# A change to a kernel

A Trainium2 kernel in raw Bass. Each change is traced through the code before it is run; then its result is given, and at the end why.

## The inputs

From the reference program:

~~~python
D_MODEL = 1024
BATCH = 1
SEQ = 256
DEPTH = 1
DEC_BATCH = 8
DEC_SEQ = 1
PAST_LEN = 2048
PAGE_SIZE = 128
D_MIX = D_MODEL
CONV_CH = D_MIX // 2
CONV_WIDTH = 31
GDN_HEADS = 4
GDN_DK = 128
GDN_DV = 128
GDN_QK = GDN_HEADS * GDN_DK
GDN_V = GDN_HEADS * GDN_DV
QKV_CH = 2 * GDN_QK + GDN_V
SHORT_CONV = 4
GDN_CHUNK = 64
N_MEM = 256
X_HEADS = 4
X_HEAD_DIM = D_MODEL // X_HEADS
N_EXPERTS = 32
TOP_K = 4
D_EXPERT = D_MODEL
SWIGLU_LIMIT = 7.0
SWIGLU_ALPHA = 1.702
NORM_EPS = 1e-6
OFF_QKV = 2 * CONV_CH
OFF_Z = OFF_QKV + QKV_CH
OFF_A = OFF_Z + GDN_V
OFF_B = OFF_A + GDN_HEADS
P_IN = OFF_B + GDN_HEADS
kernel_name = 'hymba_conformer_gdn_moe_step'
~~~

The reference program's inputs, by name, type and shape:

~~~text
x_prompt: float32 [1, 256, 1024]
mem_prompt: float32 [1, 256, 1024]
x_sample: float32 [8, 1, 1024]
state_conformer_conv: float32 [1, 8, 30, 512]
state_gdn_conv: float32 [1, 8, 3, 1536]
state_gdn: float32 [1, 8, 4, 128, 128]
cache_mem_k: float32 [1, 8, 256, 4, 256]
cache_mem_v: float32 [1, 8, 256, 4, 256]
w_in: float32 [1, 1024, 3080]
b_glu: float32 [1, 1024]
w_dw: float32 [1, 31, 512]
b_dw: float32 [1, 512]
ln_g: float32 [1, 512]
ln_b: float32 [1, 512]
w_sc: float32 [1, 4, 1536]
a_log: float32 [1, 4]
dt_bias: float32 [1, 4]
g_onorm: float32 [1, 128]
w_out: float32 [1, 1024, 1024]
g_mix: float32 [1, 1024]
g_xattn: float32 [1, 1024]
g_mem: float32 [1, 1024]
w_xq: float32 [1, 1024, 1024]
w_mk: float32 [1, 1024, 1024]
w_mv: float32 [1, 1024, 1024]
w_xo: float32 [1, 1024, 1024]
g_moe: float32 [1, 1024]
w_router: float32 [1, 1024, 32]
b_router: float32 [1, 32]
w_gu: float32 [1, 32, 1024, 2048]
b_gu: float32 [1, 32, 2048]
w_dn: float32 [1, 32, 1024, 1024]
b_dn: float32 [1, 32, 1024]
g_final: float32 [1024]
~~~

## The kernel

This version passes the check below. Parts that the changes do not touch are left out, as marked.

~~~python
import math
from contextlib import ExitStack
import concourse.bass as bass
from concourse import mybir
ALU = mybir.AluOpType
ACT = mybir.ActivationFunctionType
AX = mybir.AxisListType
F32 = mybir.dt.float32
I32 = mybir.dt.int32
U32 = mybir.dt.uint32
P = 128
def pre_moe_jobs(levels, sample_groups):
    jobs = [("x_t", c) for c in range(6)] + [("gmix",), ("x_t", 6), ("x_t", 7), ("x_root",)]
    jobs += [("qkv", 0), ("param", 0), ("param", 1), ("short_hist",), ("ab",), ("qkv", 1), ("ab_t",)]
    jobs += [("qkv", 2), ("qkv", 3)] + [("conv_hist", j) for j in range(2)]
    for f in range(4, 9):
        jobs += [("qkv", f)]
        if f == 5:
            jobs += [("decay_small",)]
        if f == 6:
            jobs += [("tail_g", 0)]
        if f == 7:
            jobs += [("row_t",)]
    jobs += [("qkv", 9), ("qkv", 10), ("tail_g", 1), ("qkv", 11)]
    jobs += [("z", 0)] + [("l2", f) for f in (4, 5, 6, 7)] + [("tail_g", 2)]
    jobs += [("decay_row", 0), ("decay_row", 1), ("beta_row", 0), ("beta_row", 1)]
    jobs += [("l2", f) for f in (0, 1, 2, 3)] + [("z", 1), ("kk", 0), ("kk", 1), ("z", 2)]
    jobs += [("inv_t", 0, 0), ("inv_t", 0, 1)]
# ... lines 29 to 31 left out
    for lv in range(1, levels):
        jobs += turned[lv] + [("inv_x", lv, 0), ("inv_x", lv, 1)]
        jobs += solved[lv] + [("inv_d", lv, 0), ("inv_d", lv, 1)]
        if lv < levels - 1:
            jobs += merged[lv] + [("inv_t", lv, 0), ("inv_t", lv, 1)]
    jobs += [("s_rd",), ("w_neg",), ("v_new", 0), ("mem_t", 0), ("mem_t", 1), ("state", 0), ("o_t", 0), ("s_vrow",)]
    jobs += [("mem_t", 2), ("mem_t", 3), ("v_new", 1), ("mem_t", 4), ("mem_t", 5), ("state", 1), ("o_t", 1)]
    jobs += [("mem_t", 6), ("mem_t", 7), ("mk", 0)]
    jobs += [("s_outer", g) for g in range(sample_groups)]
    jobs += [("mk", 1), ("mk", 2)] + [("o_norm", h) for h in range(4)] + [("mk", 3), ("ln_mean",), ("mv", 0)]
    jobs += [("mk_t", j) for j in range(4)] + [("ln_var",), ("mv", 1)]
    jobs += [("w_out", d) for d in range(8)]
    jobs += [("q_s",), ("x_norm",)] + [("xq", d) for d in range(8)]
    for t in range(2):
        jobs += [("score", t, 0), ("score", t, 1)]
# ... lines 47 to 56 stand in the diff
    (x_prompt, mem_prompt, x_sample, st_conf, st_short, st_gdn, cache_k, cache_v, w_in, b_glu, w_dw, b_dw,
     ln_g, ln_b, w_sc, a_log, dt_bias, g_onorm, w_out, g_mix, g_xattn, g_mem, w_xq, w_mk, w_mv, w_xo, g_moe,
     w_router, b_router, w_gu, b_gu, w_dn, b_dn, g_final) = a
    (y_prompt, y_sample, o_conf_p, o_short_p, o_gdn_p, o_mem_k, o_mem_v, o_conf_s, o_short_s, o_gdn_s) = outs
    TP = x_prompt.shape[1]
    TS = x_sample.shape[0]
    T = TP + TS
    D = x_prompt.shape[2]
    KT = D // P
    NT = TP // P
    H = st_gdn.shape[2]
    BH = TS * H
    E = w_gu.shape[1]
# ... lines 70 to 73 left out
    QF = w_sc.shape[2] // P
# ... lines 75 to 77 left out
    XD = cache_k.shape[4]
# ... lines 79 to 86 left out
    ROWS = [(0, 0, P), (1, P, P), (2, TP, TS)]
    with ExitStack() as ctx:
# ... lines 89 to 92 left out
        def sem(name):
            if name not in sems:
                sems[name] = ctx.enter_context(nc.semaphore(name))
            return sems[name]
        banks = ctx.enter_context(nc.psum_tensor("banks", [P, 8 * 512], F32))
        bank = [banks[:, 512 * i:512 * (i + 1)] for i in range(8)]
# ... lines 99 to 102 left out
        def ps(key):
            return bank[job(key) % 8]
        def open_bank(pe, key):
            n = job(key)
            if n >= 8:
                pe.wait_ge(sem(f"drained{n % 8}"), n // 8)
# ... lines 109 to 111 left out
        def filled(ins, key):
            ins.then_inc(sem(f"filled{job(key) % 8}"), 1)
        def drained(ins, key):
            ins.then_inc(sem(f"drained{job(key) % 8}"), 1)
        first_banks = [job(("h_tok", i)) % 8 for i in (4, 5, 0, 1)]
        def wait_filled(eng, *key):
            eng.wait_ge(sem(f"filled{job(key) % 8}"), uses(key))
        def wait_drained(eng, *key):
            eng.wait_ge(sem(f"drained{job(key) % 8}"), uses(key))
        ring = sb("ring", [P, 12, 2048])
        region_m = sb("region_m", [P, 8192])
        region_p = sb("region_p", [P, 10560])
# ... lines 124 to 127 left out
        ident = sb("ident", [P, P])
        tri = sb("tri", [P, P])
        tri_strict = sb("tri_strict", [P, P])
        ones = sb("ones", [P, P])
# ... lines 132 to 134 left out
        xT = sb("xT", [P, KT, T])
        hT = sb("hT", [P, KT, T])
        mix = sb("mix", [P, KT, T])
# ... lines 138 to 141 left out
        wab = sb("wab", [P, KT, E])
        iota_s = wab.rearrange("p k n -> p (k n)")[:, 0:2 * SLOTS]
        own_slot = wab.rearrange("p k n -> p (k n)")[:, 2 * SLOTS:2 * SLOTS + E]
        wr = carve(late, 1576, KT * E, "p (k n) -> p k n", k=KT)
# ... lines 146 to 152 left out
        qkv = carve(region_p, 3204, QF * T, "p (f t) -> p f t", f=QF)
# ... lines 154 to 189 left out
        qT = carve(region_p, 0, KT * T, "p (c t) -> p c t", c=KT)
        oT = carve(region_p, 2112, KT * T, "p (c t) -> p c t", c=KT)
# ... lines 192 to 215 left out
        x3_sq = carve(region_p, 0, KT * T)
        x3_sq_long = carve(region_p, 0, KT * T + 32 - TS)
# ... lines 218 to 225 left out
        h_tok = carve(region_p, 0, 3 * D, "p (t d) -> p t d", t=3)
# ... lines 227 to 231 left out
        mask = carve(region_p, 3392, 3 * E, "p (t e) -> p t e", t=3)
# ... lines 233 to 241 left out
        hg_rows = carve(region_p, 4904, 512)
# ... lines 243 to 355 left out
        def _(sp):
# ... lines 357 to 387 left out
            for g, (_, w, c0) in enumerate(GROUPS):
# ... lines 389 to 412 left out
                if g:
                    sp.dma_start(wslot(g), cols(w, c0)).then_inc(sem(f"group{g % 4}"), 16)
# ... lines 415 to 434 left out
            for n in (4, 5, 6, 7):
                if n == 4:
                    wait_filled(sp, "s_attn", 1)
                elif n == 6:
                    for d in range(8):
                        wait_filled(sp, "attn", d)
# ... lines 441 to 443 left out
            wait_filled(sp, "s_attn_t")
# ... lines 445 to 448 left out
            wait_drained(sp, "logits_t")
            fetch(9)
            for i in range(6):
                wait_filled(sp, "h_tok", i)
# ... lines 453 to 487 left out
        def _(pool):
            pool.memset(ones[:, :], 1.0).then_inc(sem("ones_set"), 1)
# ... lines 490 to 553 left out
            for j in range(3):
                wait_drained(pool, "tail_g", j)
                c0 = j * 512
                pool.dma_start(o_short_p[0, 0, :, c0:c0 + 512], tail_g_rows[j][0:HS, :]).then_inc(sem("tails_out"), 16)
                pool.dma_start(o_short_s[0, :, HS - 1, c0:c0 + 512], tail_g_rows[j][HS:HS + TS, :]).then_inc(
# ... lines 559 to 582 left out
            for d in range(8):
                wait_drained(pool, "attn", d)
            wait_filled(pool, "s_attn", 1)
# ... lines 586 to 590 left out
        def _(pe):
            def project(key, g, f, src, width, ready=None):
                open_bank(pe, key)
                if key == ("qkv", 0):
                    pe.wait_ge(sem("group0a"), 16)
                else:
                    pe.wait_ge(sem(f"group{g % 4}"), 16 * (g // 4 + 1))
                w = wslot(g)
                for k in range(KT):
                    if ready is not None:
                        ready(k)
                    if key == ("qkv", 0) and k == 4:
                        pe.wait_ge(sem("group0"), 16)
                    m = pe.matmul(ps(key)[:, 0:width], w[:, k, f * P:(f + 1) * P], src[:, k, 0:width],
                                  start=(k == 0), stop=(k == KT - 1))
                filled(m, key)
            def token_sums(key, sq, s, copies):
                open_bank(pe, key)
                pe.wait_ge(sem(s), 1)
                for t in range(NT):
                    pe.matmul(ps(key)[:, 2 * t:2 * t + 2], sq[:, t * P:(t + 1) * P], ones[:, 0:2], start=True, stop=True)
                for j in range(copies):
                    m = pe.matmul(ps(key)[32 * j:32 * j + 32, 2 * NT:2 * NT + 2], sq[:, TP:TP + 32], ones[:, 0:2],
# ... lines 614 to 620 stand in the diff
                for t in range(NT):
                    pe.matmul(ps(key)[:, 2 * t:2 * t + 2], sq[:, c0 + t * P:c0 + (t + 1) * P], ones[:, 0:2],
# ... lines 623 to 629 stand in the diff
                pe.wait_ge(sem("ln_sum"), n)
                filled(pe.matmul(ps(key)[:, 0:T], ones[:, :], sig[:, 0, :], start=True, stop=True), key)
            def narrow(key, w, ready):
                open_bank(pe, key)
                for k in range(KT):
                    ready(k)
                    j = k % 4
                    m = pe.matmul(ps(key)[j * E:(j + 1) * E, 0:T], w[:, k, :], hT[:, k, :], start=(k < 4),
                                  stop=(k >= 4))
                filled(m, key)
            def fold_rows(key, src, n):
                open_bank(pe, key)
                wait_drained(pe, src)
                pe.wait_ge(sem("fold"), 1)
                for t, r0, m in ROWS:
                    ins = pe.matmul(ps(key)[0:m, n * t:n * t + n], folded[:, r0:r0 + m], fold[:, 0:n], start=True,
# ... lines 646 to 652 stand in the diff
                              ones[:, :].unsqueeze(1).to_broadcast([P, r, P]), start=True, stop=True)
            pe.wait_ge(sem("ones_set"), 1)
            for key in sorted(JOB, key=JOB.get):
                kind = key[0]
# ... lines 657 to 659 left out
                if kind == "gmix":
# ... lines 661 to 663 left out
                    filled(pe.transpose(ps(key)[:, 0:8], rows[0:8, 0, :], ident[0:8, 0:8]), key)
                elif kind == "param":
# ... lines 666 to 669 left out
                    filled(pe.transpose(ps(key)[:, 0:n], rows[0:n, key[1], :], ident[0:n, 0:n]), key)
                elif kind == "x_t":
# ... lines 672 to 675 left out
                    for t, r0, m in ROWS:
                        if c == 0:
                            pe.wait_ge(sem(("x0_in", "x1_in", "xs_in")[t]), 16)
                        ins = pe.transpose(ps(key)[:, r0:r0 + m], x_tok[0:m, t, c * P:(c + 1) * P], ident[0:m, 0:m])
                    filled(ins, key)
                elif kind == "x_root":
                    open_bank(pe, key)
                    pe.wait_ge(sem("x_rs"), 1)
                    for t, r0, m in ROWS:
                        ins = pe.matmul(ps(key)[:, r0:r0 + m], x_rs[0:m, t:t + 1].to_broadcast([m, P]),
                                        ident[0:m, 0:m], start=True, stop=True)
                    filled(ins, key)
                elif kind == "short_hist":
# ... lines 689 to 691 left out
                    for f in range(QF):
                        ins = pe.transpose(ps(key)[:, f * n:(f + 1) * n], short_rows[:, f * P:(f + 1) * P],
                                           ident[0:n, 0:n])
# ... lines 695 to 700 left out
                elif kind == "qkv":
                    project(key, key[1] // 4, key[1] % 4, hT, T, lambda k: pe.wait_ge(sem("h_mix"), k + 1))
                elif kind == "z":
                    project(key, 3, key[1], hT, T)
                elif kind == "glu_b":
                    project(key, 4, key[1], hT, T)
                elif kind == "glu_a":
                    project(key, 5, key[1], hT, T)
                elif kind == "decay_small":
# ... lines 710 to 713 left out
                    for c in range(NT):
                        ins = pe.matmul(ps(key)[:, 8 + 4 * c:12 + 4 * c], ones[:, :], g_log[:, c, :], start=True,
                                        stop=True)
                    filled(ins, key)
                elif kind in ("decay_row", "beta_row"):
# ... lines 719 to 721 left out
                    filled(pe.matmul(ps(key)[:, :], ones[32 * j:32 * j + 32, :],
                                     row_blocks[32 * j:32 * j + 32].rearrange("p h n -> p (h n)"), start=True,
                                     stop=True), key)
                elif kind == "row_t":
                    open_bank(pe, key)
                    pe.wait_ge(sem("row_pad"), 1)
                    filled(pe.transpose(ps(key)[:, 0:P], row_pad.rearrange("p j r -> p (j r)"), ident[:, :]), key)
                elif kind == "l2":
# ... lines 730 to 732 left out
                    filled(pe.matmul(ps(key)[:, 0:T], ones[:, :], mix_sq[:, f, :], start=True, stop=True), key)
                elif kind in ("v_tok", "k_tok"):
# ... lines 735 to 741 left out
                    for h in range(H):
                        ins = pe.transpose(ps(key)[:, h * P:(h + 1) * P], qkv[:, f0 + h, c * P:(c + 1) * P],
                                           ident[:, :])
# ... lines 745 to 856 left out
                elif kind in ("s_krow", "s_vrow"):
# ... lines 858 to 860 left out
                    filled(pe.transpose(ps(key)[:, 0:P], src.rearrange("p j r -> p (j r)"), ident[:, :]), key)
# ... lines 862 to 890 left out
                elif kind == "mem_t":
# ... lines 892 to 894 left out
                    for t in range(2):
                        ins = pe.transpose(ps(key)[:, t * P:(t + 1) * P], mem_tok[:, t, key[1] * P:(key[1] + 1) * P],
                                           ident[:, :])
                    filled(ins, key)
                elif kind in ("mk", "mv"):
# ... lines 900 to 903 left out
                    for k in range(KT):
                        wait_drained(pe, "mem_t", k)
                        ins = pe.matmul(ps(key)[:, :], memT[:, k, t * P:(t + 1) * P], wslot(g)[:, k, :],
                                        start=(k == 0), stop=(k == KT - 1))
                    filled(ins, key)
                elif kind == "mk_t":
# ... lines 910 to 912 left out
                    for u in range(2):
                        for t in range(2):
                            ct = 2 * key[1] + u
                            ins = pe.transpose(ps(key)[:, (2 * u + t) * P:(2 * u + t + 1) * P],
                                               mk_tok[:, t, ct * P:(ct + 1) * P], ident[:, :])
                    filled(ins, key)
                elif kind == "o_norm":
# ... lines 920 to 922 left out
                    filled(pe.matmul(ps(key)[:, 0:T], ones[:, :], mix[:, h, :], start=True, stop=True), key)
                elif kind == "conv_hist":
                    open_bank(pe, key)
                    pe.wait_ge(sem("conv_rows_in"), 16)
                    for u in range(2):
                        f = 2 * key[1] + u
                        for a2 in range(2):
                            c0 = (2 * u + a2) * 120
                            ins = pe.transpose(ps(key)[:, c0:c0 + 120], conv_rows[0:120, a2, f * P:(f + 1) * P],
                                               ident[0:120, 0:120])
                    filled(ins, key)
                elif kind == "tail_g":
                    open_bank(pe, key)
                    for u in range(4):
                        wait_drained(pe, "qkv", 4 * key[1] + u)
                        ins = pe.transpose(ps(key)[0:HS + TS, u * P:(u + 1) * P],
                                           u_raw[:, 4 * key[1] + u, TP:TP + HS + TS], ident[:, :])
                    filled(ins, key)
                elif kind == "tail_c":
# ... lines 942 to 944 left out
                    for f in range(CF):
                        ins = pe.transpose(ps(key)[0:HC + TS, f * P:(f + 1) * P], glu[:, f, TP:TP + HC + TS],
                                           ident[:, :])
# ... lines 948 to 952 left out
                elif kind == "w_out":
                    if key[1] == 0:
                        pe.wait_ge(sem("mix_conv"), CF)
                        pe.wait_ge(sem("mix_gdn"), 1)
                    project(key, 9 + key[1] // 4, key[1] % 4, mix, T)
# ... lines 958 to 964 stand in the diff
                        pe.wait_ge(sem(f"group{g % 4}"), 16 * (g // 4 + 1))
                    for k in range(KT):
                        pe.wait_ge(sem("h_xattn"), k + 1)
                        for h in range(XH):
                            c0 = (h % 2) * XD
                            ins = pe.matmul(ps(key)[32 * h:32 * h + TS, 0:XD], hT[:, k, TP:T],
                                            wslot(11 + h // 2)[:, k, c0:c0 + XD], start=(k == 0), stop=(k == KT - 1))
                    filled(ins, key)
                elif kind == "score":
                    t, hp = key[1:]
                    open_bank(pe, key)
                    for j in range(4):
                        wait_drained(pe, "mk_t", j)
                        wait_drained(pe, "xq", 4 * hp + j)
                    for u in range(2):
                        h = 2 * hp + u
                        for dd in range(2):
                            ins = pe.matmul(ps(key)[:, u * NMEM:(u + 1) * NMEM], qT[:, 2 * h + dd, t * P:(t + 1) * P],
                                            mkT[:, 2 * h + dd, :], start=(dd == 0), stop=(dd == 1))
                    filled(ins, key)
                elif kind == "prob_t":
# ... lines 986 to 988 left out
                    for u in range(2):
                        for m in range(2):
                            ins = pe.transpose(ps(key)[:, (2 * u + m) * P:(2 * u + m + 1) * P],
                                               probs[:, t, 2 * hp + u, m * P:(m + 1) * P], ident[:, :])
                    filled(ins, key)
                elif kind == "attn":
# ... lines 995 to 1001 left out
                    for m in range(2):
                        ins = pe.matmul(ps(key)[:, 0:TP], mv_tok[:, m, d * P:(d + 1) * P], pT[:, h, m, :],
                                        start=(m == 0), stop=(m == 1))
                    filled(ins, key)
                elif kind == "s_score_t":
                    open_bank(pe, key)
                    pe.wait_ge(sem("k_used"), TS)
                    for m in range(2):
                        ins = pe.transpose(ps(key)[0:BH, m * P:(m + 1) * P], s_sc[:, m, :], ident[:, :])
                    filled(ins, key)
                elif kind == "s_prob_t":
                    open_bank(pe, key)
                    pe.wait_ge(sem("s_probs"), 1)
                    for m in range(2):
                        ins = pe.transpose(ps(key)[:, m * BH:(m + 1) * BH], s_pr[:, m * P:(m + 1) * P],
                                           ident[0:BH, 0:BH])
                    filled(ins, key)
                elif kind == "s_attn":
                    open_bank(pe, key)
                    wait_drained(pe, "s_prob_t")
# ... lines 1022 to 1033 left out
                elif kind == "s_attn_t":
                    open_bank(pe, key)
                    wait_drained(pe, "s_attn", 1)
                    for n in range(4):
                        ins = pe.transpose(ps(key)[:, n * P:(n + 1) * P], s_attn_rows[:, n * P:(n + 1) * P],
# ... lines 1039 to 1063 stand in the diff
                    t, hf = divmod(key[1], 2)
                    _, r0, m = ROWS[t]
                    open_bank(pe, key)
                    for u in range(4):
                        ins = pe.transpose(ps(key)[0:m, u * P:(u + 1) * P], hT[:, 4 * hf + u, r0:r0 + m], ident[:, :])
                    filled(ins, key)
                elif kind == "position":
                    open_bank(pe, key)
                    pe.wait_ge(sem("mask"), 1)
                    o = ps(key)
# ... lines 1074 to 1084 stand in the diff
                for u, rhs in ((0, rhs0), (1, rhs1)):
                    ins = pe.matmul(bank[n][u * SLOTS:(u + 1) * SLOTS, :], lhs, rhs, start=start, stop=stop)
                return ins
            def first_gather():
                for c in range(2):
                    bank_free(first_banks[c])
                for t in (2, 0, 1):
                    _, r0, m = ROWS[t]
                    for hf in range(2):
                        wait_drained(pe, "h_tok", 2 * t + hf)
                    if t == 0:
                        wait_drained(pe, "h_tok", 2)
                        wait_drained(pe, "h_tok", 3)
# ... lines 1098 to 1103 left out
                    gather_part(c, 1, False, True).then_inc(sem("gathered"), 1)
            def gather_part(c, t, start, stop):
                m = ROWS[t][2]
                for u in range(2):
# ... lines 1108 to 1122 stand in the diff
                for t, r0, m in ROWS[0:NT]:
                    ins = halves(2, sel[0:m, t, :], h_tok[0:m, t, 0:512], h_tok[0:m, t, 512:1024], t == 0, t == NT - 1)
                ins.then_inc(sem("gathered"), 1)
            def turn(n, dst_bank, s):
                for c in range(4):
                    ins = pe.transpose(bank[dst_bank][:, c * P:(c + 1) * P], n[:, c * P:(c + 1) * P], ident[:, :])
                ins.then_inc(sem(s), 1)
            def turn_gathered(i):
                pe.wait_ge(sem("hg_rows_ready"), i + 3)
                pe.wait_ge(sem("hg_ready"), i + 2)
                turn(hg_rows, 3, "hg_t")
            def turn_gates(i, n=6):
                pe.wait_ge(sem("gsel_ready"), i + 1)
                for t, r0, m in ROWS:
                    ins = pe.transpose(bank[n][:, r0:r0 + m], gsel[0:m, t, :], ident[0:m, 0:m])
# ... lines 1138 to 1141 left out
            def add_bias(n, r, start):
                b = bias_sb[r * E:(r + 1) * E, :]
                for u, rhs in enumerate((b[:, 0:512], b[:, 512:D]) if r == 2 else line_halves(b)):
                    pe.matmul(bank[n][u * SLOTS:(u + 1) * SLOTS, :], one_hot[r * E:(r + 1) * E, :], rhs, start=start,
                              stop=False)
            def scatter(i, part):
                if part == 0:
                    pe.wait_ge(sem("scat_sb"), i + 1)
                    pe.wait_ge(sem("y_ready"), i + 1)
                for n in range(4 * part, 4 * part + 4):
# ... lines 1152 to 1154 left out
                        pe.wait_ge(sem("gu_read"), i + 2)
                    if n >= 4:
                        pe.wait_ge(sem("scat_added"), 8 * i + (n - 2))
                    pe.matmul(bank[SCATTER_BANKS[n % 4]][:, 0:T], y_rows[u * SLOTS:(u + 1) * SLOTS, c * P:(c + 1) * P],
# ... lines 1159 to 1166 stand in the diff
                pe.wait_ge(sem("gu_read"), i + 1)
                pe.wait_ge(sem("scat_added"), 8 * i + 1)
            def rows_in(i):
                pe.wait_ge(sem("hg_ready"), i + 3)
            def wait_piece(q, u, where, s):
                n = PIECES * u + s
                if where == "first":
# ... lines 1174 to 1176 left out
                else:
                    j = n % NSLOT
                    if where == "last":
                        pe.wait_ge(sem(f"piece{j}"), landed_last(q, n))
# ... lines 1181 to 1190 stand in the diff
                    w = piece_cols(j, 2 * v * D, 2 * (v + 1) * D)
                    for g in range(2):
                        ins = halves(g, x_k, *line_halves(w[:, g * D:(g + 1) * D]),
                                     s == 0 and v == 0, s == 3 and v == 1)
                ins.then_inc(sem("piece_used"), 1)
# ... lines 1196 to 1201 left out
            def second_weights(q, u, where, pieces=(4, 5)):
                pe.wait_ge(sem("act_t_ready"), UNROLL * q + u + 1)
                for s in pieces:
                    j = wait_piece(q, u, where, s)
# ... lines 1206 to 1210 left out
            def item(q, u, where):
                i = UNROLL * q + u
                place_free(i)
                if where == "first" and q == 0 and u == 0:
# ... lines 1215 to 1224 stand in the diff
                biases(i)
                weights(q, u, where, 3)
                gather(i + 1)
                scatter(i, 0)
# ... lines 1229 to 1232 left out
                second_weights(q, u, where)
# ... lines 1234 to 1245 left out
            def residual_rows(t, hf):
                _, r0, m = ROWS[t]
                for k in range(4):
                    pe.matmul(final[t][:, hf * 512 + k * P:hf * 512 + (k + 1) * P], xT[:, 4 * hf + k, r0:r0 + P],
                              ident[:, :], start=(k == 0), stop=False)
            def residual_sample():
                pe.wait_ge(sem("xs_pad"), 2)
                for d in range(KT):
                    j, c = divmod(d, 2)
                    pe.matmul(final_s[32 * j:32 * (j + 1), c * P:(c + 1) * P], xs_pad[:, d, :], ident[:, :],
                              start=(c == 0), stop=False)
            def scatter_rows(t, stop, c0=0, c1=512):
                _, r0, m = ROWS[t]
                for hf in range(2):
                    ins = pe.matmul(final[t][:, hf * 512 + c0:hf * 512 + c1],
                                    scat[hf * SLOTS:(hf + 1) * SLOTS, r0:r0 + P],
                                    y_rows[hf * SLOTS:(hf + 1) * SLOTS, c0:c1], start=False, stop=stop)
                if stop:
                    ins.then_inc(sem("final_rows"), 1)
            def scatter_sample(stop):
                for j in range(4):
                    hf, c = divmod(j, 2)
                    ins = pe.matmul(final_s[32 * j:32 * j + TS, :], scat[hf * SLOTS:(hf + 1) * SLOTS, TP:T],
# ... lines 1269 to 1273 left out
            weights(last_quad, u, "last", 0)
            weights(last_quad, u, "last", 1)
            for hf in range(2):
                residual_rows(0, hf)
            weights(last_quad, u, "last", 2)
            turn_gates(last, 4)
            biases(last)
            weights(last_quad, u, "last", 3)
# ... lines 1282 to 1285 left out
            def turn_half(h, dst_bank):
                for c in range(2 * h, 2 * h + 2):
                    ins = pe.transpose(bank[dst_bank][:, c * P:(c + 1) * P], act_rows[:, c * P:(c + 1) * P],
                                       ident[:, :])
# ... lines 1290 to 1324 left out
        def _(act):
# ... lines 1326 to 1341 left out
            def gain_and_square(kind, d, gain, sq, h_sem, sq_sem):
# ... lines 1343 to 1345 left out
                else:
                    act.mul(hT[:, d, :], xT[:, d, :], pcol(gain, d)).then_inc(sem(h_sem), 1)
# ... lines 1348 to 1361 left out
            for c in range(2, 8):
                wait_filled(act, "x_t", c)
                drained(act.copy(xT[:, c, :], ps(("x_t", c))[:, 0:T]), ("x_t", c))
# ... lines 1365 to 1376 left out
            def silu_qkv(f):
                act.wait_ge(sem("qkv_conv"), f + 1)
                act.activation(qkv[:, f, :], qkv[:, f, :], ACT.Silu).then_inc(sem("qkv_silu"), 1)
            def tail_g(j):
                wait_filled(act, "tail_g", j)
                drained(act.copy(tail_g_rows[j], ps(("tail_g", j))[0:HS + TS, :]), ("tail_g", j))
            for f in range(QF):
                wait_filled(act, "qkv", f)
                drained(act.copy(u_raw[:, f, HS:HS + T], ps(("qkv", f))[:, 0:T]), ("qkv", f))
# ... lines 1386 to 1389 left out
                if f == 4:
                    for j in range(2):
                        wait_filled(act, "conv_hist", j)
                        drained(act.copy(conv_hist[:, 2 * j:2 * j + 2].rearrange("p f b j -> p (f b j)"),
# ... lines 1394 to 1396 left out
                if 2 <= f < 2 * H + 2:
                    act.wait_ge(sem("qkv_silu"), f - 1)
                    act.activation(mix_sq[:, f - 2, :], qkv[:, f - 2, :], ACT.Square).then_inc(sem("qk_sq"), 1)
            def z_copy(i):
                wait_filled(act, "z", i)
                drained(act.copy(zg[:, i, :], ps(("z", i))[:, 0:T]), ("z", i))
# ... lines 1403 to 1424 left out
            for c in range(NT):
                wait_filled(act, "beta_row", c)
                drained(act.copy(beta_row[c].rearrange("p h n -> p (h n)"), ps(("beta_row", c))[:, :]),
# ... lines 1428 to 1439 left out
            for key in order[JOB[("inv_t", 0, 0)]:JOB[("mk", 0)]]:
                if key[0] in ("inv_x", "inv_t"):
# ... lines 1442 to 1444 left out
                    if lv > MASKED or (key[0] == "inv_t" and lv == MASKED):
                        b = slice(HB, P) if key[0] == "inv_x" else slice(0, HB)
                        ins = act.copy(half[c][b].rearrange("p h n -> p (h n)"), ps(key)[b, 0:H * HB])
                    else:
                        for b in LOWER if lv == MASKED else [slice(0, P)]:
                            ins = act.copy(quarter[c][b].rearrange("p h n -> p (h n)"), ps(key)[b, 0:H * QB])
# ... lines 1451 to 1455 left out
                elif key[0] == "tail_c":
                    wait_filled(act, "tail_c")
                    drained(act.copy(tail_rows[0:HC + TS, :], ps(("tail_c",))[0:HC + TS, :]), ("tail_c",))
                elif key[0] == "s_krow":
                    wait_filled(act, "s_krow")
                    drained(act.copy(k_row, ps(("s_krow",))[:, 0:P]), ("s_krow",))
                elif key[0] == "s_decay":
# ... lines 1463 to 1465 left out
                    drained(act.copy(s_beta, ps(("s_decay",))[:, BH:2 * BH]), ("s_decay",))
                elif key[0] == "s_read":
                    m = key[1]
                    wait_filled(act, "s_read", m)
                    drained(act.copy(s_prod[m], ps(("s_read", m))[:, :]), ("s_read", m))
# ... lines 1471 to 1473 left out
                elif key[0] == "v_new":
                    c = key[1]
                    wait_filled(act, "v_new", c)
                    drained(act.copy(v_new[c].rearrange("p h n -> p (h n)"), ps(("v_new", c))[:, :]), ("v_new", c))
# ... lines 1478 to 1515 left out
            for j in range(4):
                wait_filled(act, "mk_t", j)
                drained(act.copy(mkT[:, 2 * j:2 * j + 2, :].rearrange("p a b -> p (a b)"), ps(("mk_t", j))[:, :]),
# ... lines 1519 to 1531 left out
            wait_filled(act, "q_s")
            for h in range(XH):
                ins = act.mul(q_s[:, h * XD:(h + 1) * XD], ps(("q_s",))[32 * h:32 * h + TS, 0:XD],
                              x2_rs[32 * h:32 * h + TS, 2:3])
            drained(ins, ("q_s",))
# ... lines 1537 to 1543 stand in the diff
                    for u in range(2):
                        h = 2 * hp + u
                        ins = act.activation(probs[:, t, h, :], ps(("score", t, hp))[:, u * NMEM:(u + 1) * NMEM],
                                             ACT.Exp, scale=x2_rs[:, t:t + 1], bias=nmx[:, 4 * t + h:4 * t + h + 1],
                                             accum_out=ssum[:, 4 * t + h:4 * t + h + 1])
# ... lines 1549 to 1555 left out
            for t in range(2):
                for hp in range(2):
                    wait_filled(act, "prob_t", t, hp)
                    drained(act.copy(pT[:, 2 * hp:2 * hp + 2, :, t * P:(t + 1) * P],
                                     ps(("prob_t", t, hp))[:, :].rearrange("p (h u t) -> p h u t", h=2, u=2)),
                            ("prob_t", t, hp))
            wait_filled(act, "s_attn", 0)
            drained(act.copy(s_attn_rows, ps(("s_attn", 0))[:, :]), ("s_attn", 0))
            for d in range(8):
                gain_and_square("xo", d, "moe", x3_sq, "h_moe", "x3_sq")
            wait_filled(act, "logits")
            drained(act.copy(folded, ps(("logits",))[:, 0:T]), ("logits",))
            wait_filled(act, "moe_norm")
            link(act.activation(x3_rs, ps(("moe_norm",))[:, 0:6:2], ACT.Ln, bias=eps_t[:, 0:1], scale=1.0 / D))
            drained(act.activation(x3_rs, x3_rs, ACT.Exp, scale=-0.5), ("moe_norm",))
            wait_drained(act, "moe_norm")
            for i in (4, 5, 0, 1, 2, 3):
                t, hf = divmod(i, 2)
                m = ROWS[t][2]
                wait_filled(act, "h_tok", i)
                drained(act.mul(h_tok[0:m, t, hf * 512:(hf + 1) * 512].rearrange("p (v q) -> p v q", v=4),
                                ps(("h_tok", i))[0:m, :].rearrange("p (q v) -> p v q", v=4),
                                x3_rs[0:m, t:t + 1]), ("h_tok", i))
# ... lines 1579 to 1582 left out
            def scatter_matrix(i, n):
                act.wait_ge(sem("scat_t"), i + 1)
                act.copy(scat, bank[n][:, 0:T]).then_inc(sem("scat_sb"), 1)
            def gathered_rows(i):
                act.wait_ge(sem("gathered"), i + 2)
                act.copy(hg_rows, bank[2][:, :]).then_inc(sem("hg_rows_ready"), 1)
            def gathered_columns(i, n):
                act.wait_ge(sem("hg_t"), i + 2)
                act.copy(hg.rearrange("p c (u s) -> p (c u) s", u=2)[:, :, 0:n],
                         bank[3][:, :].rearrange("p (c s) -> p c s", s=SLOTS)[:, :, 0:n]).then_inc(sem("hg_ready"), 1)
            for c in range(2):
                act.wait_ge(sem("gathered"), c + 1)
# ... lines 1595 to 1601 stand in the diff
            act.preload_act_table(ACT.Sigmoid)
            act.wait_ge(sem("routed"), 3)
            last = act.value_load(last_item_i[0:1, 0:1], min_val=E - 1, max_val=5 * E - 1)
            def sigmoid(i):
                act.wait_ge(sem("glu_clipped"), i + 1)
                act.activation(sg, xg, ACT.Sigmoid, scale=1.702).then_inc(sem("sigmoid"), 1)
            def act_columns(i, n):
                act.wait_ge(sem("act_turned"), i + 1)
                act.copy(act_t.rearrange("p c m -> p (c m)"), bank[n][:, :]).then_inc(sem("act_t_ready"), 1)
            with act.Fori(0, last) as i:
# ... lines 1612 to 1617 left out
                act.copy(y_rows, bank[5][:, :]).then_inc(sem("y_ready"), 1)
# ... lines 1619 to 1623 left out
            for h, n in ((0, 4), (1, 1)):
                act.wait_ge(sem("act_turned"), last + h + 1)
                act.copy(act_t[:, 2 * h:2 * h + 2, :].rearrange("p c m -> p (c m)"),
                         bank[n][:, h * 256:(h + 1) * 256]).then_inc(sem("act_t_ready"), 1)
# ... lines 1628 to 1630 left out
            for c in range(2):
                act.copy(y_rows[:, c * 256:(c + 1) * 256], bank[5][:, c * 256:(c + 1) * 256]).then_inc(
# ... lines 1633 to 1644 left out
            final_root(bank[4][:, 0:1], 2)
# ... lines 1646 to 1652 left out
        def _(dve):
# ... lines 1654 to 1658 left out
            def add_squares(sq, k, s, last=KT - 1):
                dve.wait_ge(sem(f"{s}_sq"), k + 1)
                ins = dve.tensor_tensor(sq[:, 0:T], sq[:, 0:T], sq[:, k * T:(k + 1) * T], ALU.add)
                if k < last:
                    link(ins)
                else:
                    ins.then_inc(sem(f"{s}_sum"), 1)
# ... lines 1666 to 1687 left out
            for c in range(8):
                wait_drained(dve, "x_t", c)
                ins = dve.scalar_tensor_tensor(out=hT[:, c, :], in0=xT[:, c, :], scalar=pcol("mix", c),
# ... lines 1691 to 1696 left out
            dve.tensor_reduce(fold, ident[:, :].rearrange("p (c n) -> p n c", n=E), AX.X, ALU.add).then_inc(
# ... lines 1698 to 1713 left out
            def conv_short(f):
                wait_drained(dve, "qkv", f)
# ... lines 1716 to 1774 left out
            def unit_vectors(n, fs):
                dve.wait_ge(sem("inv_len"), n)
                for f in fs:
                    dve.tensor_tensor(qkv[:, f, :], qkv[:, f, :], inv_len[:, f, :], ALU.mult).then_inc(
# ... lines 1779 to 1847 left out
            for key in order[JOB[("inv_t", 0, 0)]:JOB[("w_neg",)]]:
# ... lines 1849 to 1851 left out
                if key == ("inv_x", 2, 0):
                    dve.tensor_tensor(s_kq.rearrange("p (b h) -> p h b", b=TS), qkv[:, 0:H, TP:T],
                                      qkv[:, H:2 * H, TP:T], ALU.mult).then_inc(sem("s_kq"), 1)
                    dve.tensor_tensor(q_g[1], q_g[1], qkv[:, 0:H, P:2 * P], ALU.mult).then_inc(sem("q_g"), 1)
# ... lines 1856 to 1921 left out
            drained(dve.tensor_tensor(mix[:, H:2 * H, TP:T], s_o.rearrange("p (b h) -> p h b", b=TS),
# ... lines 1923 to 1978 left out
            for d in range(8):
                add_to_x("w_out", d)
                if d >= 2:
                    add_squares(x2_sq, d - 1, "x2")
            add_squares(x2_sq, 7, "x2")
# ... lines 1984 to 2018 left out
            wait_filled(dve, "s_prob_t")
            dve.wait_ge(sem("s_pT_zero"), 1)
            for m in range(2):
                for b in range(TS):
                    c = m * BH + b * XH
                    ins = dve.tensor_copy(s_pT[:, m, b, b * XH:(b + 1) * XH], ps(("s_prob_t",))[:, c:c + XH])
            drained(ins, ("s_prob_t",))
# ... lines 2026 to 2037 stand in the diff
                for e in range(2):
                    h = 2 * q + e
# ... lines 2040 to 2045 stand in the diff
            dve.memset(xl, 0.0).then_inc(sem("gu_read"), 1)
            dve.memset(act_t, 0.0).then_inc(sem("scat_added"), 1)
            for d in range(8):
                add_to_x("xo", d)
                if d == KT - 1:
                    wait_drained(dve, "xo", d)
# ... lines 2052 to 2058 stand in the diff
            link(dve.memset(key8, -1e38))
            link(dve.memset(lg[:, :, E:E + 4], -1e38))
            wait_filled(dve, "logits_t")
            wait_drained(dve, "moe_norm")
            for t, _, m in ROWS:
                ins = dve.scalar_tensor_tensor(out=lg[0:m, t, 0:E], in0=ps(("logits_t",))[0:m, t * E:(t + 1) * E],
                                               scalar=x3_rs[0:m, t:t + 1], in1=br_bc[0:m, :], op0=ALU.mult,
                                               op1=ALU.add)
            drained(ins, ("logits_t",))
            wait_drained(dve, "logits_t")
# ... lines 2069 to 2073 left out
            dve.tensor_tensor(mask, lg_rep[:, :, 0:E], lg[:, :, 0:E], ALU.not_equal).then_inc(sem("mask"), 1)
            dve.wait_ge(sem("mask"), 1)
            dve.wait_ge(sem("sample_slots"), 2)
            dve.tensor_tensor(posm[:, 2, :], own_slot[:, :], mask[:, 2, :], ALU.mult)
# ... lines 2078 to 2080 left out
            drained(dve.scalar_tensor_tensor(out=posm[:, 0:2, :], in0=pp[:, 0:2 * E].rearrange("p (t e) -> p t e", t=2),
                                             scalar=1.0, in1=mask[:, 0:2, :], op0=ALU.add, op1=ALU.mult), ("position",))
# ... lines 2083 to 2093 left out
            def add_rows(i):
                for n in range(8):
                    d = ADD_ORDER[n]
                    dve.wait_ge(sem("scattered"), 8 * i + (n + 1))
                    dve.tensor_tensor(xT[:, d, :], xT[:, d, :], bank[SCATTER_BANKS[n % 4]][:, 0:T], ALU.add).then_inc(
# ... lines 2099 to 2105 left out
            link(dve.tensor_tensor(gate, gate, mask, ALU.mult))
# ... lines 2107 to 2112 left out
            wait_filled(dve, "count")
            drained(dve.tensor_reduce(cmax[:, 0:1], ps(("count",))[:, 0:E], AX.X, ALU.max), ("count",))
            wait_drained(dve, "count")
# ... lines 2116 to 2123 left out
            def activate(i):
                dve.wait_ge(sem("piece_used"), PIECES * i + 4)
                dve.tensor_scalar(xg, bank[0][:, :], 7.0, None, ALU.min).then_inc(sem("glu_clipped"), 1)
                dve.tensor_scalar(xl, bank[1][:, :], 7.0, -7.0, ALU.min, ALU.max).then_inc(sem("gu_read"), 1)
# ... lines 2128 to 2135 left out
            def activate_last(i):
# ... lines 2137 to 2141 left out
                def clip_gate(h):
                    ins = dve.tensor_scalar(packed(xg, h), half(bank[0][:, :], h), 7.0, None, ALU.min)
                    ins.then_inc(sem("glu_clipped"), 1)
                def line(h):
                    link(dve.tensor_scalar(packed(xl, h), half(bank[1][:, :], h), 7.0, -7.0, ALU.min, ALU.max))
# ... lines 2147 to 2176 left out
            dve.tensor_copy(xs_pad[:, :, 0:TS], xT[:, :, TP:T]).then_inc(sem("xs_pad"), 1)
# ... lines 2178 to 2210 left out
~~~

## The check

Each version is built for the chip and then run in the instruction-level simulator with its race detector on. The run must end, and the outputs must be finite and agree with the reference within bounds. A version can fail by a data race, a semaphore race, a deadlock, NaN or inf, wrong values, a read of memory that it has not written, or a refusal by the build. The simulator fills memory that was never written with NaN and refuses most reads of bytes that still belong to an earlier tile.

## Change 1, to the kernel above

~~~diff
--- before.py
+++ after.py
@@ -47,10 +47,10 @@
     jobs += [("mv", 2), ("s_score_t",), ("mv", 3)]
     for t in range(2):
         jobs += [("prob_t", t, 0), ("prob_t", t, 1)]
-    jobs += [("s_prob_t",), ("attn", 0), ("attn", 1), ("s_attn", 0)] + [("attn", d) for d in range(2, 7)]
-    jobs += [("s_attn", 1), ("attn", 7), ("s_attn_t",)]
+    jobs += [("s_prob_t",), ("attn", 0), ("attn", 1), ("s_attn", 0)] + [("attn", d) for d in range(2, 6)]
+    jobs += [("s_attn", 1), ("attn", 6), ("s_attn_t",), ("attn", 7)]
     jobs += [("xo", d) for d in range(8)]
-    jobs += [("logits",), ("moe_norm",), ("logits_t",)] + [("h_tok", i) for i in (4, 5, 0, 1, 2, 3)]
+    jobs += [("moe_norm",), ("logits",), ("logits_t",)] + [("h_tok", i) for i in (4, 5, 0, 1, 2, 3)]
     jobs += [("position",), ("count",)]
     return jobs
 def bass_hymba_step(nc, a, outs):
@@ -614,7 +614,7 @@
                                   start=True, stop=True)
                 filled(m, key)
             def last_token_sums(key, sq, part):
-                c0 = part * (KT - 1) * T
+                c0 = (0, KT - 2, KT - 1)[part] * T
                 zeros = tri_strict[:, 0:1].to_broadcast([P, 2 * NT + 2])
                 if part == 0:
                     pe.matmul(ps(key)[:, 0:2 * NT + 2], ones[:, :], zeros, start=True, stop=False)
@@ -623,7 +623,7 @@
                               start=False, stop=False)
                 pe.matmul(ps(key)[0:32, 2 * NT:2 * NT + 2], sq[:, c0 + TP:c0 + TP + 32], ones[:, 0:2],
                           start=False, stop=False)
-                if part == 1:
+                if part == 2:
                     filled(pe.matmul(ps(key)[:, 0:2 * NT + 2], ones[:, :], zeros, start=False, stop=True), key)
             def column_sums(key, n):
                 open_bank(pe, key)
@@ -646,7 +646,7 @@
                                     stop=True)
                 filled(ins, key)
             BUSY = {("x_t", 0): (4, 4), ("x_t", 2): (1, 1), ("x_t", 4): (1, 1), ("x_t", 6): (1, 1), ("x_root",): (3, 1),
-                    ("qkv", 0): (4, 1), ("xo", 0): (1, 4)}
+                    ("qkv", 0): (4, 1)}
             def stay_busy(dst, n, r=4):
                 for _ in range(n):
                     pe.matmul(dst[:, 0:r * P].rearrange("p (r n) -> p r n", r=r), ones[:, :],
@@ -958,7 +958,7 @@
                 elif kind == "x_norm":
                     token_sums(key, x2_sq, "x2_sum", 4)
                 elif kind == "xq":
-                    project(key, 11 + key[1] // 4, key[1] % 4, hT, T)
+                    project(key, 11 + key[1] // 4, key[1] % 4, hT, TP)
                 elif kind == "q_s":
                     open_bank(pe, key)
                     for g in (11, 12):
@@ -1039,25 +1039,23 @@
                                            ident[:, :])
                     filled(ins, key)
                 elif kind == "xo":
-                    if key[1] == 0:
-                        for d in range(8):
-                            wait_drained(pe, "attn", d)
-                        wait_drained(pe, "s_attn_t")
-                    project(key, 14 + key[1] // 4, key[1] % 4, oT, T)
+                    wait_drained(pe, "s_attn_t")
+                    project(key, 14 + key[1] // 4, key[1] % 4, oT, T, lambda k: wait_drained(pe, "attn", k))
                 elif kind == "moe_norm":
                     open_bank(pe, key)
-                    pe.wait_ge(sem("x3_sum"), 2)
+                    pe.wait_ge(sem("x3_sum"), 1)
                     last_token_sums(key, x3_sq_long, 0)
-                    pe.wait_ge(sem("x3_sq"), KT)
-                    last_token_sums(key, x3_sq_long, 1)
                 elif kind == "logits":
                     pe.wait_ge(sem("wr_in"), 32)
                     def chunk_ready(k):
                         if k == KT - 1:
-                            pe.wait_ge(sem("x3_sum"), 1)
+                            pe.wait_ge(sem("x3_sum"), 2)
                         else:
                             pe.wait_ge(sem("h_moe"), k + 1)
                     narrow(key, wr, chunk_ready)
+                    pe.wait_ge(sem("x3_sq"), KT)
+                    for part in (1, 2):
+                        last_token_sums(("moe_norm",), x3_sq_long, part)
                 elif kind == "logits_t":
                     fold_rows(key, "logits", E)
                 elif kind == "h_tok":
@@ -1074,11 +1072,6 @@
                     pe.matmul(o[:, 0:E], tri_strict[:, :], mask[:, 0, :], start=True, stop=True)
                     pe.matmul(o[:, E:2 * E], ones[:, :], mask[:, 0, :], start=True, stop=False)
                     filled(pe.matmul(o[:, E:2 * E], tri_strict[:, :], mask[:, 1, :], start=False, stop=True), key)
-                elif kind == "count":
-                    open_bank(pe, key)
-                    o = ps(key)
-                    pe.matmul(o[:, 0:E], ones[:, :], mask[:, 0, :], start=True, stop=False)
-                    filled(pe.matmul(o[:, 0:E], ones[:, :], mask[:, 1, :], start=False, stop=True), key)
             def bank_free(n):
                 pe.wait_ge(sem(f"drained{n}"), (N_PRE - 1 - n) // 8 + 1)
             def halves(n, lhs, rhs0, rhs1, start, stop):
@@ -1108,15 +1101,19 @@
                     ins = pe.matmul(bank[first_banks[c]][u * SLOTS:(u + 1) * SLOTS, 0:256], sel[0:m, t, :],
                                     h_tok[0:m, t, u * 512 + c * 256:u * 512 + (c + 1) * 256], start=start, stop=stop)
                 return ins
-            def first_turn():
-                for c in range(2):
-                    bank_free(first_banks[2 + c])
-                    pe.wait_ge(sem("hg_rows_ready"), c + 2)
-                    pe.wait_ge(sem("hg_ready"), 1)
-                    for k in range(2):
-                        ins = pe.transpose(bank[first_banks[2 + c]][:, k * P:(k + 1) * P],
-                                           hg_rows[:, (2 * c + k) * P:(2 * c + k + 1) * P], ident[:, :])
-                    ins.then_inc(sem("hg_t"), 1)
+            def counts():
+                open_bank(pe, ("count",))
+                o = ps(("count",))
+                pe.matmul(o[:, 0:E], ones[:, :], mask[:, 0, :], start=True, stop=False)
+                filled(pe.matmul(o[:, 0:E], ones[:, :], mask[:, 1, :], start=False, stop=True), ("count",))
+            def first_turn(c):
+                bank_free(first_banks[2 + c])
+                pe.wait_ge(sem("hg_rows_ready"), c + 2)
+                pe.wait_ge(sem("hg_ready"), 1)
+                for k in range(2):
+                    ins = pe.transpose(bank[first_banks[2 + c]][:, k * P:(k + 1) * P],
+                                       hg_rows[:, (2 * c + k) * P:(2 * c + k + 1) * P], ident[:, :])
+                ins.then_inc(sem("hg_t"), 1)
             def gather(i):
                 pe.wait_ge(sem("sel_ready"), i + 1)
                 pe.wait_ge(sem("hg_rows_ready"), i + 2)
@@ -1159,8 +1156,9 @@
                               scat[u * SLOTS:(u + 1) * SLOTS, :], start=True, stop=True).then_inc(
                         sem("scattered"), 1)
             first_gather()
-            first_turn()
-            for n in range(8):
+            counts()
+            first_turn(0)
+            for n in (0, 1):
                 if n not in first_banks:
                     bank_free(n)
             def place_free(i):
@@ -1181,10 +1179,12 @@
                     elif s % 2 == 0:
                         pe.wait_ge(sem(f"piece{j}"), landed(q, n))
                 return j
-            def weights(q, u, where, s):
+            def weights(q, u, where, s, halfway=None):
                 j = wait_piece(q, u, where, s)
                 n = PIECES * u + s
                 for v in range(2):
+                    if v == 1 and halfway is not None:
+                        halfway()
                     if where == "last" and n == LAST_GU and v == 1:
                         pe.wait_ge(sem("last_half"), 16)
                     x_k = hg[:, 2 * (s % 2) + v, (s // 2) * SLOTS:(s // 2 + 1) * SLOTS]
@@ -1215,10 +1215,15 @@
                     pe.wait_ge(sem("hg_ready"), 2)
                 else:
                     rows_in(i)
-                weights(q, u, where, 0)
                 if where == "first" and q == 0 and u == 0:
+                    weights(q, u, where, 0, lambda: first_turn(1))
+                    for n in range(2, 8):
+                        if n not in first_banks:
+                            bank_free(n)
                     rows_in(0)
                     pe.wait_ge(sem("biases_in"), 16 * 3)
+                else:
+                    weights(q, u, where, 0)
                 for s in range(1, 3):
                     weights(q, u, where, s)
                 turn_gates(i)
@@ -1537,7 +1542,7 @@
             act.wait_ge(sem("s_state_out"), 32)
             for d in range(8):
                 wait_filled(act, "xq", d)
-                drained(act.copy(qT[:, d, :], ps(("xq", d))[:, 0:T]), ("xq", d))
+                drained(act.copy(qT[:, d, 0:TP], ps(("xq", d))[:, 0:TP]), ("xq", d))
             for t in range(2):
                 for hp in range(2):
                     act.wait_ge(sem("neg_max"), 2 * t + hp + 1)
@@ -1595,7 +1600,6 @@
                 act.wait_ge(sem("hg_rows_ready"), c + 1)
                 act.copy(hg_rows[:, c * 256:(c + 1) * 256], bank[first_banks[c]][:, 0:256]).then_inc(
                     sem("hg_rows_ready"), 1)
-            for c in range(2):
                 act.wait_ge(sem("hg_t"), c + 1)
                 act.copy(hg[:, 2 * c:2 * c + 2, :].rearrange("p c m -> p (c m)"), bank[first_banks[2 + c]][:, 0:256]).then_inc(
                     sem("hg_ready"), 1)
@@ -2026,12 +2030,12 @@
             def attn_rows(d):
                 wait_filled(dve, "attn", d)
                 drained(dve.tensor_copy(oT[:, d, 0:TP], ps(("attn", d))[:, 0:TP]), ("attn", d))
-            for d in range(7):
+            for d in range(6):
                 attn_rows(d)
             wait_filled(dve, "s_attn", 1)
             wait_drained(dve, "s_attn", 0)
             drained(dve.tensor_tensor(s_attn_rows, s_attn_rows, ps(("s_attn", 1))[:, :], ALU.add), ("s_attn", 1))
-            attn_rows(7)
+            attn_rows(6)
             wait_filled(dve, "s_attn_t")
             v = ps(("s_attn_t",))[:, :].rearrange("p (e u m q b h) -> p e u m q b h", e=2, u=2, m=2, q=2, b=TS)
             for q in range(2):
@@ -2040,6 +2044,7 @@
                     ins = dve.tensor_reduce(oT[:, 2 * h:2 * h + 2, TP:T], v[:, e, :, :, q, :, h].rearrange(
                         "p u m b -> p u b m"), AX.X, ALU.add)
             drained(ins, ("s_attn_t",))
+            attn_rows(7)
             dve.memset(y_rows, 0.0).then_inc(sem("y_ready"), 1)
             dve.memset(hg_rows, 0.0).then_inc(sem("hg_rows_ready"), 1)
             dve.memset(hg, 0.0).then_inc(sem("hg_ready"), 1)
@@ -2052,7 +2057,8 @@
                     dve.tensor_scalar(hT[:, d, :], xT[:, d, :], pcol("moe", d), None, ALU.mult).then_inc(
                         sem("x3_sum"), 1)
                 if d >= 2:
-                    add_squares(x3_sq, d - 1, "x3", KT - 2)
+                    if d < KT - 1:
+                        add_squares(x3_sq, d - 1, "x3", KT - 3)
             dve.memset(lg, 0.0)
             link(dve.memset(sel[:, 2, :], 0.0))
             link(dve.tensor_copy(sel[0:TS, 2, RANKED:SLOTS], ident[0:TS, 0:TS]))
~~~

### Trace

1. Hunks, in order.
 - Jobs: tail is now attn 2-5, s_attn 1, attn 6, s_attn_t, attn 7; moe_norm precedes logits.
 - `last_token_sums`: parts start at chunks 0, 6, 7; it closes at part 2.
 - `BUSY` loses xo 0.
 - xq: width TP instead of T.
 - xo: per-chunk attn waits. moe_norm: part 0 only. logits: parts 1 and 2 follow it, and the x3_sum numbers swap.
 - count leaves the job branch; `counts()` is added, and `first_turn` takes c.
 - Startup: first_gather, counts, first_turn(0), bank_free of 0 and 1 only.
 - `weights` gets `halfway`; item 0 runs first_turn(1) there and frees banks 2-7 afterwards.
 - ACT: qT copy of TP columns; the two copy loops merge.
 - DVE: attn 6, s_attn_t, attn 7 order; add_squares stops at chunk 5.

2. Bank arithmetic for the attention tail. With s_prob_t at relative 0: attn0=1, attn1=2, s_attn0=3, attn2..5=4..7, s_attn1=8, attn6=9, s_attn_t=10, attn7=11, xo0..7=12..19, moe_norm=20, logits=21, logits_t=22. Can an open wait on something drained later? s_attn1 needs s_prob_t (DVE, earlier), attn6 needs attn0, s_attn_t needs attn1, and attn7 needs s_attn0, drained by ACT. DVE drains attn0..5, s_attn1, attn6, s_attn_t, attn7, exactly the PE order. No cycle is formed.

3. Chunk waits in xo. k=0 waits attn 0, k=3 attn 3, k=7 attn 7; `wait_drained(pe, "s_attn_t")` covers columns TP:T of every chunk. The removed block's waits are all present again before each chunk's matmul. For xo 5 the values are already passed. Semaphore counts per bank rise monotonically, since each later use opens after the former drain.

4. DMA waits that lean on order. SP's n=4 fetch waits s_attn 1 filled, which used to follow attn 6 and now follows attn 5; n=6 still waits all attn. Fetch 4's and 5's slots are in left-out lines, so nothing is concluded there. Pool waits every attn drained explicitly.

5. xq. PE writes ps[:, 0:256], and ACT copies 0:TP. Does anything read qT[:, :, TP:T]? The printed reader is score, with `t * P:(t + 1) * P`, t=0,1, ending at 256. Sample queries come from q_s out of hT. The x3_sq alias at region_p 0 is rewritten by squares before its reads. Closed by the score slice.

6. Square sums. DVE d=2 adds chunk 1, d=4 adds chunk 3, d=6 adds chunk 5, and `k < last` with last=5 makes that the increment: x3_sum=1. d=7 adds nothing and writes hT chunk 7: x3_sum=2. Moe_norm part 0 waits 1, the right event; logits k=7 waits 2, also right. Chunk sum: 0..5 folded, 6 by part 1, 7 by part 2: each once.

7. Overreads of 32 columns with TP=256, T=264. Part 0 reads 256:288, ending in chunk 1, whose square was awaited before its add. Part 1 starts at 6*264 and reads 24 columns of chunk 7, after `x3_sq >= KT`. Part 2 ends at 7*264+288=2136, 24 elements into oT chunk 0, written by attn_rows(0). Only rows beyond the eight samples take these. The final zero matmul closes the whole group.

8. Interleaving moe_norm and logits. Their banks are neighbours (20 and 21 mod 8), so the logits matmuls' start flag cannot clear moe_norm's has_written bits; the Trainium skill's PSUM page limits the clear to one bank. ACT waits logits first, then moe_norm; PE fills them in that order. Of those two drains, logits_t waits only the logits one. Open of moe_norm waits xo 0 drained. No deadlock.

9. counts. From the end of N jobs: count N-1, position N-2, h_tok 3 N-3, h_tok 2 N-4, first_banks N-5..N-8. Could first_gather wait on count's own bank? N-1 differs mod 8 from N-8..N-5, so `bank_free` there waits only for h_tok. counts opens on logits_t, drained. Its mask operand was awaited in position. It comes after first_gather, so sel must be made before DVE's `wait_filled(dve, "count")`; the sel lines are left out. DVE lines between position and the count wait have room for it, but this is not shown.

10. Half-turn handshake. hg_rows_ready: DVE memset 1. ACT c=0: gathered>=1, copy, 2. PE first_turn(0) waits 2, hg_t=1. ACT waits hg_t 1, copies hg[:, 0:2], hg_ready=2. ACT c=1: gathered 2 is already due from first_gather, hg_rows_ready=3, then it waits hg_t 2. PE item 0 waits hg_ready 2, runs v=0 on hg chunk 0, then first_turn(1) waits hg_rows_ready 3, giving hg_t=2 and hg_ready=3. ACT raises hg_ready to 2 and hg_rows_ready to 3 before it waits hg_t 2. v=1 reads hg chunk 1, covered by value 2; s=1 reads chunks 2 and 3 after rows_in(0), value 3. Numbers agree at every trip.

11. Which banks do these touch? weights(0) accumulates in banks 0 and 1; during v=0 ACT may still read first_banks[1], and between v=0 and v=1 first_turn(1) writes first_banks[3]. If either number were 0 or 1, the accumulation would be clobbered or ACT's read would race. The guard `if n not in first_banks` does not exclude this. The absolute job count depends on levels, sample_groups and left-out job lines, so it cannot be settled. N is unchanged by the diff. The split `for n in (0, 1)` frees those two before item 0, provided they are not first banks; banks 2-7 are freed before turn_gates or other banks are used.

12. Is count drained before its bank is reused? If its bank is 0 or 1, the early bank_free waits; otherwise the later loop does. DVE's drain needs the filled count, already issued, and whatever DVE waits for before it. place_free(0) needs gu_read 1 and scat_added 1, both memsets. Fine.

13. Removed stay_busy at xo 0 only wrote filler. DVE memsets of y_rows, hg_rows and hg still follow all attention drains.

14. Weighing. No printed line shows a fault: sums, counts and waits match. The riskiest new access is first_turn(1)'s bank write between two accumulating halves in banks 0 and 1. The hg side closes by `rows_in(0)`, and the bank side rests on unseen numbering. A clash with ACT's read would likely show as a race. The forecast is a pass with that reservation.

Verdict before the run: it passes the check (chance of passing: 72 in 100).

### Result

The version passed the check. It also gave the right result on a Trainium2 chip.

## Why change 1 passed

A near version failed with a data race:

~~~text
RaceCondition: Single-core race (core 0)
READ(region_p) without proper synchronization with prior op WRITE(region_p) which is Activation instruction #216, but this READ is only synchronized with Activation instructions through #215.
Prior Instruction I-5516 : ACT Activation wait:S[drained5]>=25 out=[dt.float32@region_p_set+1848:[[10560, 128], [1, 264]]] in=[dt.float32@xT_set+1848:[[2112, 128], [1, 264]], 0, 1, 0] func=ActivationFunctionType.Square  update:S[x3_sq]++1
[cut]
~~~

From that version to this one:

~~~diff
--- before.py
+++ after.py
@@ -1054,6 +1054,6 @@
                             pe.wait_ge(sem("h_moe"), k + 1)
                     narrow(key, wr, chunk_ready)
+                    pe.wait_ge(sem("x3_sq"), KT)
                     for part in (1, 2):
-                        pe.wait_ge(sem("x3_sq"), KT - 2 + part)
                         last_token_sums(("moe_norm",), x3_sq_long, part)
                 elif kind == "logits_t":
~~~

The place most easily broken is the tail of the sum of squares. `last_token_sums` reads `sq[:, c0 + TP:c0 + TP + 32]`, although a chunk has only 8 sample columns after `TP`. For part 1, `c0` is 6·264 = 1584, so the read covers columns 1840 to 1871. The last 24 of them belong to chunk 7, which starts at 1848. Part 1 therefore needs the square of chunk 7 as well as that of chunk 6.

The line `pe.wait_ge(sem("x3_sq"), KT)` before the loop waits for all eight squares. The near version waited for `KT - 2 + part`, which is 7 for part 1 and 8 for part 2.

Its message names a Square written at `region_p_set+1848`, 264 wide, which increments `x3_sq`. That is chunk 7. The reader was synchronized only through the preceding Activation instruction. The message does not name the reader; it is likely the part 1 sample matmul.

The rule comes from the code and the message: the wait must cover the widest column range read, not the chunk that gives the operand its name. Part 2 ends at 2136, 24 columns into `oT` chunk 0, written by `attn_rows(0)` long before.

The trace in hindsight. The forecast was right. Step 7 decided it: part 1 "reads 24 columns of chunk 7, after `x3_sq >= KT`". Step 14 nevertheless named `first_turn(1)` as the riskiest access.

Step 11 rested on unseen numbering. The message helps: `drained5` at 25 is likely the drain of xo 7, so that job is 8·24 + 5 = 197. Then h_tok 4, 5, 0, 1 are jobs 201 to 204 and `first_banks` is 1, 2, 3, 4. `first_turn(1)` writes bank 4, clear of banks 0 and 1. ACT's read of bank 1 precedes `hg_rows_ready` 2, which PE awaits.

Steps 4 and 9 leaned on left-out lines for the fetch slots and the `sel` order; the pass shows no fault there.

To carry over. When a fixed-width matmul operand is split by chunk and reads past its chunk's last column, compute the end column of each part and check that the wait covers the writer of the next chunk too.
